# A change to a kernel

A Trainium2 kernel in raw Bass. Each change is traced through the code before it is run; then its result is given, and at the end why.

## The inputs

From the reference program:

~~~python
D_MODEL = 1024
BATCH = 1
SEQ = 512
DEPTH = 2
CHUNK = 64
Q_BLOCK = 128
RMS_EPS = 1e-6
ROPE_THETA = 500000.0
MLA_ROPE_THETA = 10000.0
MACARON_WEIGHT = 0.5
N_MOD = 9
D_FF = 2816
FOX_HEADS = 8
FOX_HD = 64
FOX_GATE_BIAS = 3.0
DSA_HEADS = 8
DSA_HD = 64
DSA_ROT = DSA_HD // 4
IDX_HEADS = 4
IDX_HD = 64
IDX_ROT = IDX_HD // 4
DSA_TOPK_MAX = 256
MLA_HEADS = 8
MLA_NOPE = 128
MLA_ROPE = 64
MLA_V = 128
MLA_Q_LORA = 384
MLA_KV_LORA = 256
MLA_DOWN = MLA_Q_LORA + MLA_KV_LORA + MLA_ROPE
HYB_SIZES = (FOX_HEADS * FOX_HD, FOX_HEADS * FOX_HD, FOX_HEADS * FOX_HD, FOX_HEADS,
             DSA_HEADS * DSA_HD, DSA_HEADS * DSA_HD, DSA_HEADS * DSA_HD,
             IDX_HEADS * IDX_HD, IDX_HEADS, IDX_HD)
HYB_IN = sum(HYB_SIZES)
HYB_OUT = FOX_HEADS * FOX_HD + DSA_HEADS * DSA_HD
N_EVEN = (DEPTH + 1) // 2
N_ODD = DEPTH // 2
D_FF_2 = 4 * D_MODEL
EPS = 1e-6
NEG_BIG = -1e30
M_HEADS = 4
M_DIM = D_MODEL // 16
M_WIDTH = M_HEADS * M_DIM
M_CONV = 4
M_CHUNK = 128
def setup_inputs(seed=0):
    out = dict(first_inputs(seed))
    for name, value in second_inputs(seed + 1).items():
        if name != "x":
            out[name + "_2"] = value
    return out
def setup_inputs(seed=0):
    import zlib
    import numpy as np
    out = dict(_drawn_inputs(seed))
    spreads = {}
    factors = {'norm_g': 5.083,
     'fox_b_f': 3.504,
     'mla_q_norm': 8.0,
     'mla_kv_norm': 8.0,
     'mlstm_norm_g_2': 8.0,
     'diff_q_norm_g_2': 7.515,
     'diff_k_norm_g_2': 7.57,
     'diff_subln_g_2': 4.37,
     'hgrn_lb_param_2': 3.283,
     'hgrn_norm_g_2': 8.0}
    for name, (base, spread) in spreads.items():
        noise = np.random.default_rng([zlib.crc32(name.encode()), seed]).standard_normal(out[name].shape)
        drawn = base * np.exp(spread * noise) if base else spread * noise
        out[name] = __import__('jax').numpy.asarray(drawn.astype(out[name].dtype))
    for name, factor in factors.items():
        out[name] = (out[name] * factor).astype(out[name].dtype)
    return out
~~~

## The kernel

This version passes the check below. Parts that the changes do not touch are left out, as marked.

~~~python
import math
from contextlib import ExitStack
import numpy as np
import concourse.bass as bass
from concourse import mybir
F32 = mybir.dt.float32
F32R = mybir.dt.float32r
I32 = mybir.dt.int32
U32 = mybir.dt.uint32
ALU = mybir.AluOpType
ACT = mybir.ActivationFunctionType
AX = mybir.AxisListType
P = 128
T = 512
NB = T // P
D = 1024
DC = D // P
FF = 2816
FC = FF // P
FF2 = 4 * D
FC2 = FF2 // P
DEPTH = 2
N_MOD = 9
# ... lines 24 to 32 left out
RING = 4
SLAB = 16 * P
UP0 = 8
# ... lines 36 to 38 left out
N_ADA = DEPTH * N_MOD * D // 256
# ... lines 40 to 56 left out
def slab_loop(eng, n, body, chains=(), unroll=RING, peel=None):
    peel = n % unroll if peel is None else min(peel, n)
    for r in range(peel):
        body(r, 0)
    turns = (n - peel) // unroll
    done = peel
    if turns >= 2:
        for ch, per in chains:
            ch.enter(per * unroll)
        with eng.Fori(0, turns) as it:
            for ch, _ in chains:
                ch.it = it
            for u in range(unroll):
                body(peel + u, it)
        for ch, _ in chains:
            ch.leave(turns)
        done += turns * unroll
    for r in range(done, n):
        body(r, 0)
class Chain:
    def __init__(self, eng, sem):
        self.eng, self.sem, self.n = eng, sem, 0
        self.it, self.per, self.base = None, 0, 0
# ... lines 80 to 84 left out
        self.it = None
    def __call__(self, ins):
        self.n += 1
        ins.then_inc(self.sem, 1)
        self.eng.wait_ge(self.sem, self.n if self.it is None else self.it * self.per + self.n)
class Place:
    def __init__(self, eng, sems):
        self.eng, self.sems = eng, sems
        self.slab = self.group = self.ada = 0
# ... lines 94 to 100 stand in the diff
        self.seen[name] = self.seen.get(name, 0) + n
        self.eng.wait_ge(self.sems(name), self.seen[name])
    def passed(self, name, n=1):
        self.seen[name] = self.seen.get(name, 0) + n
    def groups_taken(self):
# ... lines 106 to 113 left out
class Fresh:
    def __init__(self, high, first, late=0):
        self.high, self.first, self.late = high, first, late
def at(value, it, per):
    return value if isinstance(it, int) else it * per + value
# ... lines 119 to 122 left out
XQ, XK, XO, AQ, AK, HQ, HF, HG, GI, GF, XV, AV, HV, SP = 0, 2, 4, 6, 10, 14, 16, 18, 20, 21, 22, 24, 28, 30
def build(nc, x, small, consts, consts2, pos, adab, w, out):
    with ExitStack() as ctx:
        sems = {}
        def s(name):
            if name not in sems:
                sems[name] = ctx.enter_context(nc.semaphore(name))
            return sems[name]
        place = {}
        def sb(name, shape, dt=F32):
            place[name] = -(-place.get("end", nc.sbuf_base) // 32) * 32
            place["end"] = place[name] + 4 * int(np.prod(shape[1:]))
            assert place["end"] <= nc.sbuf_usable_end, (name, place["end"], nc.sbuf_usable_end)
            return nc.alloc_sbuf_tensor_at(name, shape, dt, offset=place[name])
        def over(name, shape, base, chunk=0):
            return nc.alloc_sbuf_tensor_at(name, shape, F32R, offset=place[base] + 4 * T * chunk)
        h = sb("h", [P, DC, T])
        u = sb("u", [P, DC, T])
        big = sb("big", [P, 32, T])
        wk = sb("wk", [P, 6, T])
        tabs = sb("tabs", [P, 4, T])
        ring = sb("ring", [P, RING, SLAB])
        S = sb("S", [P, 2, T])
        E = sb("E", [P, 4, T])
        ET = sb("ET", [P, 2, T])
        ada_in = sb("ada_in", [P, 2, DC * 256])
        ada_acc = sb("ada_acc", [P, 256])
        cst = sb("cst", [P, NCONST])
        sm = sb("sm", [P, NSMALL])
        mod = sb("mod", [P, N_ADA * 2])
        modb = sb("modb", [P, N_ADA * 2])
        gain = sb("gain", [P, DC])
        gate = sb("gate", [P, DC])
        tmp = sb("tmp", [P, 2, 2 * T])
        rt = sb("rt", [P, T])
        rstd = sb("rstd", [P, T])
        sq = sb("sq", [P, 2, T])
        st = sb("st", [P, 64])
# ... lines 161 to 166 stand in the diff
        u_hi2 = over("u_hi2", [P, DC, T], "wk")
        w_lo = over("w_lo", [P, RING, SLAB], "ring")
        w_hi = over("w_hi", [P, 2, SLAB], "S")
        big_r = over("big_r", [P, 32, T], "big")
        posi = big[:, 24, :].bitcast(I32)
# ... lines 172 to 174 left out
        LP = [ctx.enter_context(nc.psum_tensor(f"LP{i}", [P, 2, T], F32)) for i in range(2)]
        XBS = ctx.enter_context(nc.psum_tensor("XB", [P, 4, T], F32))
        XB = [XBS[:, i, :] for i in range(4)]
# ... lines 178 to 188 left out
        def mix_col(i, b=None, n=1):
            return ada_acc[:, 0:32] if b is None else ada_acc[:, 8 * b + i:8 * b + i + n]
        em_cols, mem_cols = ada_acc[:, 32:48], ada_acc[:, 48:64]
# ... lines 192 to 206 left out
        def cc(name, a=0, n=None):
            t, (o, wd) = (cst, COFF[name]) if name in COFF else (cst2, COFF2[name])
            return t[:, o + a:o + (wd if n is None else a + n)]
# ... lines 210 to 228 left out
        def ones_row(rows, n=T):
            return cc("ones", 0, 1)[rows, :].to_broadcast([rows.stop - rows.start, n])
        def sp_(name, a=0, n=1):
            return sm[:, SOFF[name][0] + a:SOFF[name][0] + a + n]
        def blk(b):
            return slice(b * P, (b + 1) * P)
        def half(i):
            return slice(64 * (i % 2), 64 * (i % 2) + 64)
# ... lines 237 to 242 left out
        def ffn_order(up, down, ada, more=0):
            return [(up + "a", FC // 2, DC * 256, ada, 1), (down + "a", DC, FC // 2 * P, more, 1),
                    (up + "b", FC // 2, DC * 256, ada, 1), (down + "b", DC, FC // 2 * P, 0, 1)]
        ORDER = ffn_order("gu00", "dn00", FC // 2, 2)
        ORDER += [("hyb", 10, DC * 256, 0, 1), ("hybv", 4, DC * 256, 0, 1), ("hybo", 4, DC * 256, 0, 1)]
        ORDER += ffn_order("gu01", "dn01", FC // 2) + ffn_order("gu10", "dn10", FC // 2)
# ... lines 249 to 251 left out
        for l in range(DEPTH):
            ORDER += [(f"in{l}", 11, DC * 256, 0, 1), (f"inv{l}", 4, DC * 256, 0, 1), (f"wo{l}", 4, DC * 256, 0, 1)]
            for part in "ab":
                ORDER += [(f"up{l}{part}", 8, DC * 256, 0, 1), (f"down{l}{part}", DC, 16 * P, 0, 1)]
        WIDTH = {name: (n, width, ada) for name, n, width, ada, _ in ORDER}
# ... lines 257 to 274 left out
                return big_r[:, c:c + 4, :].rearrange("p a b -> p (a b)")[:, 0:width]
            return w_hi[:, q % 2, 0:width]
        def mixed_high(name, c):
            if name == "hybo":
                return big_r[:, FQ + c if c < 4 else DQ + c - 4, :]
            return big_r[:, QN + c if name == "mlao" else AV + c, :]
# ... lines 281 to 286 stand in the diff
            return 4 if pl.slab == 0 or name in ("up0a", "up1a") else n_ada if 0 < n_ada < n else None
        SLAB_ORDER = {"hyb": HYB_ORDER, "in0": IN_ORDER, "in1": IN_ORDER}
        def ada_home(a):
            if a < FIRST:
                return big[:, 4 * a:4 * a + 4, :].rearrange("p a b -> p (a b)")
            return ada_in[:, a % 2, :]
# ... lines 293 to 300 left out
        def _(sp):
            pl = Place(sp, s)
            def load_ada(a, it):
                if a < FIRST:
                    sp.dma_start(ada_home(a), w["ada"][a]).then_inc(s(f"ada_first{a}"), 16)
                    return
                if a >= FIRST + 2:
                    sp.wait_ge(s("ada_summed"), at(a - 1, it, RING))
                src = w["ada"][a] if isinstance(it, int) else w["ada"][it * RING + a]
# ... lines 310 to 325 left out
            sp.dma_start(modb[:, :], adab).then_inc(s("bias_in"), 16)
# ... lines 327 to 331 left out
            load_ada(UP0, 0)
            consts2_at = "gu11a"
            for name, n, width, _, _ in ORDER:
                n_ada = beside(pl, name)
                if name == consts2_at:
                    sp.wait_ge(s("ada_summed"), N_ADA)
                    sp.dma_start(cst2[:, 0:NCONST2], consts2).then_inc(s("const2_in"), 16)
                def load(k, it):
                    slab = pl.slab + k
                    if slab >= RING:
                        sp.wait_ge(s("lin_done"), at(slab - RING + 1, it, RING))
                        src = w[name][SLAB_ORDER[name][k] if name in SLAB_ORDER else k] if isinstance(it, int) \
                            else w[name][it * RING + k]
                        sp.dma_start(ring[:, slab % RING, 0:width], src).then_inc(s(f"w_in{slab % RING}"), 16)
                    if n_ada == n or k < n_ada:
                        load_ada(UP0 + 1 + pl.ada + k, it)
                slab_loop(sp, n, load, peel=peeled(pl, name, n, n_ada))
                pl.slab += n
                pl.ada += n_ada
            for c in range(DC):
                g = GROUPS - DC + c
                sp.wait_ge(s(f"lin_taken{g % 2}"), g // 2 + 1)
                sp.dma_start(out[:, c:c + 1, :], h[:, c:c + 1, :]).then_inc(s("out_stored"), 16)
            sp.wait_ge(s("out_stored"), 16 * DC)
        @block.tensor
        def _(pe):
# ... lines 358 to 367 stand in the diff
                n_ada = beside(pl, name)
                cut = name in CUT
                def products(o, c, n_c, a, b):
                    passes = ((a[0], b[0]), (a[0], b[1]), (a[1], b[0])) if cut else ((a, b),)
                    for i, (x_, y_) in enumerate(passes):
                        last = mm(o, x_, y_, start=c == 0 and i == 0, stop=c == n_c - 1 and i == len(passes) - 1)
                    return last
                def body(k, it):
                    slab, group = pl.slab + k, pl.group + k
                    slot, p = slab % RING, group % 2
                    if group >= 2:
                        pe.wait_ge(s(f"lin_taken{p}"), at(group // 2, it, RING // 2))
                    if cut:
                        if BESIDE[pl.cut + k]:
                            pe.wait_ge(s("wo_cut"), wo_cuts(pl.cut + k))
                        else:
                            pe.wait_ge(s("w_cut"), at(normal_cuts(pl.cut + k), it, RING))
                        high, rest = w_high(pl.cut + k, width), w_lo[:, slot, 0:width]
                    else:
                        pe.wait_ge(s(f"w_in{slot}"), at(16 * (slab // RING + 1), it, 16))
                    r = ring[:, slot, 0:width]
                    def weights(cols):
                        return (high[:, cols], rest[:, cols]) if cut else r[:, cols]
                    def tokens_of(c, b):
                        return tuple(x_[:, blk(b)] for x_ in src(c)) if cut else src(c)[:, blk(b)]
                    if kind == "down":
                        for c in range(width // P):
                            last = products(LP[p][:, 0, :], c, width // P, weights(blk(c)), src(c))
                    elif kind == "fm" and k == 0 and fresh is not None:
                        n_c = width // 256
                        def cols(c, f):
                            return slice(c * 256 + f * P, c * 256 + f * P + P)
                        for c in range(n_c):
                            pe.wait_ge(s("u_high"), fresh.first + c + 1)
                            for f in range(2):
                                mm(LP[p][:, f, :], high[:, cols(c, f)], fresh.high[:, c, :], start=c == 0, stop=False)
                                mm(LP[p][:, f, :], rest[:, cols(c, f)], fresh.high[:, c, :], start=False, stop=False)
                        if fresh.late:
                            total_sum(fresh.late)
                        for c in range(n_c):
                            pe.wait_ge(s("u_ready"), fresh.first + c + 1)
                            for f in range(2):
                                last = mm(LP[p][:, f, :], high[:, cols(c, f)], u_lo[:, c, :], start=False,
                                          stop=c == n_c - 1)
                    elif kind == "fm":
                        for c in range(width // 256):
                            for f in range(2):
                                last = products(LP[p][:, f, :], c, width // 256,
                                                weights(slice(c * 256 + f * P, c * 256 + f * P + P)), src(c))
                            if amid and c == width // 512 - 1:
                                amid(k)
                    else:
                        for b in range(NB):
                            for c in range(width // 256):
                                last = products(LPF[p][:, b * 256:(b + 1) * 256], c, width // 256,
                                                tokens_of(c, b), weights(slice(c * 256, (c + 1) * 256)))
                    last.then_inc(s("lin_done"), 1)
                    if k == 0 and fresh is not None and fresh.late:
# ... lines 426 to 437 stand in the diff
                    pe.wait_ge(s("rt_ready"), pl.norm)
                for i in range(2 if late == 2 else 1):
                    pl.got("seconds_summed" if i else "squares_summed")
                    for b in range(NB):
                        mm(XB[1][:, 4 * i + b:4 * i + b + 1], square_home(0, late, i)[:, blk(b)], cc("ones", 0, 1),
                           start=b == 0 and i == 0, stop=False)
                if pl.wo:
                    pl.got("h_squared", DC - 1)
                    for b in range(NB):
                        mm(XB[1][:, b:b + 1], square_home(DC - 2, late)[:, blk(b)], cc("ones", 0, 1), start=False, stop=False)
                for i in range(2 if late == 2 else 1):
                    pl.got("seconds" if i else "h_squared", 1 if pl.wo else DC)
                    for b in range(NB):
                        last = mm(XB[1][:, 4 * i + b:4 * i + b + 1], square_home(DC - 1, late, i)[:, blk(b)],
                                  cc("ones", 0, 1), start=False, stop=b == NB - 1 and i == (late == 2))
# ... lines 453 to 455 left out
            def spread(late=0):
                pe.wait_ge(s("rstd_ready"), pl.norm)
                if late == 2:
                    for b in range(NB):
                        mm(XB[3][:, blk(b)], first4[:, b:b + 1].to_broadcast([P, P]), cc("ident"))
                for b in range(NB):
                    last = mm(XB[0][:, blk(b)], root4(b).to_broadcast([P, P]), cc("ident"))
# ... lines 463 to 486 left out
            def hidden_src(n, per=1):
                first, high, low = pl.low, big_r[:, 0:n, :], big_r[:, n:2 * n, :]
                pl.low += n // per
                used = set()
                def src(c):
                    if c // per not in used:
                        used.add(c // per)
                        pe.wait_ge(s("h_cut"), first + c // per + 1)
                    return high[:, c, :], low[:, c, :]
                return src
            def ffn(up, down):
                src, fresh = norm(u_hi1, up == "gu00")
# ... lines 499 to 506 stand in the diff
                    if pl.rope + i >= 2:
                        pe.wait_ge(s("rope_done"), pl.rope + i - 1)
                    mm(XB[1 + (pl.rope + i) % 2][:, :], weights, big[:, c, :]).then_inc(s("rot_done"), 1)
                pl.rope += len(chunks)
            def diff_attention(l, score, val, beside):
                n_units = DIFF_H * NB
                u0, p0, h0 = 2 * l * n_units, pl.prob, pl.head
                for n in range(n_units + 3):
# ... lines 515 to 522 left out
                    if 0 <= n - 2 < n_units:
# ... lines 524 to 527 left out
                        for b in range(qb + 1):
                            last = pe.transpose(XB[3][:, blk(b)], wk[:, 4 + i % 2, blk(b)], cc("ident"))
# ... lines 530 to 540 left out
                pl.prob += n_units
                pl.head += DIFF_H
            def attention(heads, score, val, hd):
# ... lines 544 to 546 left out
                if pl.rope:
                    pe.wait_ge(s("rope_done"), pl.rope)
                u0, p0, h0 = pl.unit, pl.prob, pl.head
# ... lines 550 to 580 left out
            for a in range(UP0):
# ... lines 582 to 596 left out
                last.then_inc(s("ada_summed"), 1)
# ... lines 598 to 611 left out
            def spread_gates(first, banks):
                if first == 0:
                    pl.got("cum_ready")
                    pe.wait_ge(s("rope_done"), pl.rope)
                for i, bank in enumerate(banks):
                    if first + i >= 2:
                        pe.wait_ge(s("cum_taken"), first + i - (1 if first < 4 else 0))
# ... lines 619 to 648 left out
            def duo_attention(pairs, scores, val, beside=None):
                n_steps = pairs * NB
                for n in range(n_steps + 3):
# ... lines 652 to 667 left out
                    if n >= 3:
                        k, (g, qb) = pl.duo + n - 3, divmod(n - 3, NB)
                        if qb == 0 and pl.head + g >= 2:
                            pe.wait_ge(s("o_taken"), pl.head + g - 1)
# ... lines 672 to 680 left out
            pe.wait_ge(s("rope_done"), pl.rope)
# ... lines 682 to 699 left out
            pe.wait_ge(s("o_taken"), pl.head)
# ... lines 701 to 705 left out
            first = pl.group
# ... lines 707 to 749 left out
            pe.wait_ge(s("o_taken"), pl.head)
# ... lines 751 to 754 left out
            for l in range(DEPTH):
                src, fresh = late_norm(twice=l == 0)
                first = pl.group
# ... lines 758 to 934 left out
                pe.wait_ge(s("o_taken"), pl.head)
# ... lines 936 to 947 left out
                def out_products(k, chunks):
                    slab, group = pl.slab + k, pl.group + k
                    slot, p = slab % RING, group % 2
# ... lines 951 to 957 left out
                    for c in chunks:
                        u_high, u_rest = src(c)
                        for f in range(2):
                            o, cols = LP[p][:, f, :], slice(c * 256 + f * P, c * 256 + f * P + P)
# ... lines 962 to 994 left out
        def _(act):
# ... lines 996 to 998 left out
            def high(q, it=0):
                slab, width = CUT_SLABS[q]
                slot = slab % RING
                act.wait_ge(s(f"w_in{slot}"), at(16 * (slab // RING + 1), it, 16))
                if q >= 2:
                    act.wait_ge(s("lin_done"), at(CUT_SLABS[q - 2][0] + 1, it, RING))
                f(w_high(q, width), ring[:, slot, 0:width], ACT.Copy).then_inc(s("w_high"), 1)
            def high_quarter(q, i):
                slab, width = CUT_SLABS[q]
                slot = slab % RING
                act.wait_ge(s(f"w_in{slot}"), 16 * (slab // RING + 1))
                f(quarter(w_high(q, width), i), quarter(ring[:, slot, :], i), ACT.Copy).then_inc(s("wo_high"), 1)
# ... lines 1011 to 1105 left out
            def ffn(l, j, up, down, per=1):
# ... lines 1107 to 1111 left out
                for part in "ab":
                    g0, s0 = pl.group, pl.slab
                    def silu(k, it):
                        act.wait_ge(s("lin_done"), at(s0 + k + 1, it, RING))
# ... lines 1116 to 1197 left out
            f(csil[:, :], sp_("cond", 0, DC), ACT.Silu).then_inc(s("cond_ready"), 1)
# ... lines 1199 to 1218 left out
            def take_gates(first, banks):
                for i, bank in enumerate(banks):
                    act.wait_ge(s("cum_spread"), first + i + 1)
                    f(cum_tile(first + i), bank[:, :], ACT.Copy).then_inc(s("cum_taken"), 1)
# ... lines 1223 to 1248 left out
            first = pl.group
            def latent_square(k, it):
# ... lines 1251 to 1255 left out
                f(o, LP[(first + k) % 2][:, 0:n, :], ACT.Square).then_inc(s("latent_squared"), 1)
# ... lines 1257 to 1275 left out
            for l in range(DEPTH):
                late_rms(sp_("norm1", l * DC, DC) if l else gain, twice=l == 0)
                first = pl.group
# ... lines 1279 to 1281 left out
                def squares_of(k, it):
                    if 1 <= k < 5:
                        act.wait_ge(s("lin_done"), pl.slab + k + 1)
                        c = 22 + 2 * ((k - 1) % 2)
                        f(big[:, c:c + 2, :], LP[(first + k) % 2][:, :, :], ACT.Square).then_inc(s("qk_squared"), 1)
# ... lines 1287 to 1352 left out
                def beside_maps(n):
# ... lines 1354 to 1362 left out
                    if n == 16:
                        square_head(2, wk[:, 2, :])
                        act.wait_ge(s("probs_done"), pl.prob + DIFF_H * NB - 1)
                        memory_exp(0)
                diff_attention(l, beside_maps)
                act.wait_ge(s("probs_done"), pl.prob)
# ... lines 1369 to 1394 left out
                for part in "ab":
                    g0 = pl.group
                    pl.low += 8
                    def square(k, it):
                        p = (g0 + k) % 2
                        act.wait_ge(s(f"lin_taken{p}"), at((g0 + k) // 2 + 1, it, RING // 2))
# ... lines 1401 to 1404 left out
        def _(gp):
            pl = Place(gp, s)
            def rest(q, it=0):
                slab, width = CUT_SLABS[q]
                gp.wait_ge(s("w_high"), at(normal_cuts(q), it, RING))
# ... lines 1410 to 1431 left out
            def low_hidden(n, per):
                g0, first = pl.group, pl.low
                pl.low += n // per
                def take(k, it):
                    p = (g0 + k) % 2
                    gp.wait_ge(s("h_high"), at(first + k + 1, it, RING))
# ... lines 1438 to 1500 left out
            def turn(chunks, t, home=S):
                for i, c in enumerate(chunks):
                    k = pl.rope + i
# ... lines 1504 to 1507 left out
                pl.rope += len(chunks)
            ffn("gu00", "dn00")
            first_input()
            def rope(k, it):
# ... lines 1512 to 1517 left out
            layer("hyb", rope)
# ... lines 1519 to 1521 left out
            ffn("gu10", "dn10")
# ... lines 1523 to 1529 left out
            for l in range(DEPTH):
# ... lines 1531 to 1547 left out
                weights_only()
                for part in "ab":
                    layer(f"up{l}{part}", low_hidden(16, 2))
                    layer(f"down{l}{part}", last=part == "b")
        @block.vector
        def _(dve):
# ... lines 1554 to 1560 stand in the diff
                else:
                    dve.wait_ge(s(f"ada_in{a % 2}"), at(16 * (a // 2 - FIRST // 2 + 1), it, 16 * RING // 2))
                    wv, done = ada_in[:, a % 2, :], "ada_summed"
                part = XB[2][:, 0:256]
                if 1 < a <= UP0:
                    dve.wait_ge(s("ada_acc"), sum(b < a for b in by_dve))
                elif a > UP0:
                    dve.wait_ge(s("ada_summed"), at(a, it, RING))
                link(ts(part, wv[:, 0:256], csil[:, 0:1], None, ALU.mult))
                for c in range(1, DC):
                    if c == DC - 1 and 1 < a < UP0:
# ... lines 1572 to 1589 stand in the diff
                def one(k, it):
                    if before:
                        before(k)
# ... lines 1593 to 1608 stand in the diff
            def root_total():
                dve.wait_ge(s("rt_ready"), pl.norm + 1)
                pl.norm += 1
                dve.reciprocal(root4(0, NB), rt4).then_inc(s("rstd_ready"), 1)
            def quarter_rest(q, i):
                slab, width = CUT_SLABS[q]
                pl.got("wo_high")
                ins = tt(quarter(w_lo[:, slab % RING, :], i), quarter(ring[:, slab % RING, :], i),
                         quarter(w_high(q, width), i).bitcast(F32), ALU.subtract)
                if i == 3:
                    ins.then_inc(s("wo_cut"), 1)
# ... lines 1620 to 1636 left out
            def scale_in(dst, gains, high=None, shift=None, rooted=False):
# ... lines 1638 to 1642 left out
                for c in range(DC):
                    stt(dst[:, c, :], h[:, c, :], gains[:, c:c + 1], XB[0][:, :], ALU.mult, ALU.mult)\
                        .then_inc(s("u_scaled"), 1)
                for c in range(DC) if high is not None else ():
                    pl.got("u_high")
                    full, part = u[:, c, :], high[:, c, :].bitcast(F32)
                    if shift is None:
                        ins = tt(u_lo[:, c, :], full, part, ALU.subtract)
                    else:
                        ins = stt(u_lo[:, c, :], full, mod[:, shift + c:shift + c + 1], part, ALU.add, ALU.subtract)
                    ins.then_inc(s("u_ready"), 1)
                pl.tu += DC
            def late_input(gains, twice=False):
# ... lines 1656 to 1663 left out
                if twice:
                    link(dve.reciprocal(first4, rt4))
                    link(tt(mean4, first4, first4, ALU.mult))
                    stt(mean4, XB[1][:, NB:2 * NB], 1.0 / D, mean4, ALU.mult, ALU.mult).then_inc(s("second_mean"), 1)
# ... lines 1668 to 1678 left out
            def ada_ready(n):
                dve.wait_ge(s("ada_done"), n)
# ... lines 1681 to 1688 left out
            def cut_hidden(k, it, p, first, per, product):
                if first + k >= 2:
                    dve.wait_ge(s("h_cut"), at(first + k - 1, it, RING))
                o = tmp[:, p, (2 - per) * T:2 * T].rearrange("p (a b) -> p a b", a=per)
                product(o).then_inc(s(f"lin_taken{p}"), 1)
                dve.wait_ge(s(f"lin_taken{p}"), at((pl.group + k) // 2 + 1, it, RING // 2))
                ts(big_r[:, dyn(big, k, it, per, per), :], o, 1.0, None, ALU.mult).then_inc(s("h_high"), 1)
            def hidden(k, it, p):
                dve.wait_ge(s("silu_done"), at(pl.silu + k + 1, it, RING))
                cut_hidden(k, it, p, pl.low, 1, lambda o:
                           tt(o, tmp[:, p, 0:T].unsqueeze(1), LP[p][:, 1:2, :], ALU.mult))
            def position_table(i):
# ... lines 1701 to 1709 left out
                for freq, quarter in ((("invf16", 0), ("invf16", 1), ("invf64", 0), ("invf64", 1))[i],):
# ... lines 1711 to 1715 left out
                    link(stt(x1, x2, -C1, x1, ALU.mult, ALU.add))
                    link(stt(x1, x2, -C2, x1, ALU.mult, ALU.add))
                    link(stt(x1, x2, -C3, x1, ALU.mult, ALU.add))
# ... lines 1719 to 1721 left out
            def second_block_constants():
# ... lines 1723 to 1728 left out
                link(dve.tensor_copy(selw[:, 21:22], cc("ones", 0, 1)))
                link(dve.tensor_copy(sel8.rearrange("p (i t) -> p i t", t=64),
                                     cc("ident", 0, 8)[0:8, :].unsqueeze(2).to_broadcast([8, 8, 64])))
                lb = sp_("lb", 0, 4)
                link(tt(st[:, 16:18], lb[:, 0:2], lb[:, 2:4], ALU.max))
                for l in range(DEPTH):
                    ins = tt(st[:, 18 + 2 * l:20 + 2 * l], lb[:, 2 * l:2 * l + 2], st[:, 16:18], ALU.subtract)
                ins.then_inc(s("lb_shifted"), 1)
# ... lines 1737 to 1752 left out
                pl.got("lam_exp")
                for l in range(DEPTH):
                    init = 0.8 - 0.6 * math.exp(-0.3 * l)
                    link(tt(st[:, 50 + l:51 + l], st[:, 47 + 2 * l:48 + 2 * l], st[:, 46 + 2 * l:47 + 2 * l], ALU.subtract))
                    link(ts(st[:, 50 + l:51 + l], st[:, 50 + l:51 + l], -init, None, ALU.add))
# ... lines 1758 to 1764 stand in the diff
                    stt(o, LP[p][:, 0:1, :], g, o, ALU.mult, ALU.add).then_inc(s(f"lin_taken{p}"), 1)
                def add_and_table(k, it, p):
                    add(k, it, p)
                    if 1 <= k < 5:
                        position_table(k - 1)
                for part in "ab":
# ... lines 1771 to 1778 stand in the diff
                        mod_gate(l, j, 0.5)
                    take(down + part, add_and_table if up + part == "gu00a" else add)
            def residual(l, j, name):
                mod_gate(l, j, 1.0)
                def add(k, it, p):
                    for i in range(2):
                        c = 2 * k + i
                        ins = stt(h[:, c, :], LP[p][:, i, :], gate[:, c:c + 1], h[:, c, :], ALU.mult, ALU.add)
                    ins.then_inc(s(f"lin_taken{p}"), 1)
                take(name, add, lambda k: squares_before(k, False))
                pl.wo = True
            def plain(dst0):
                def body(k, it, p):
                    ts(big[:, bass.ds(it * 2 * RING + 2 * k + dst0, 2) if not isinstance(it, int)
                           else slice(dst0 + 2 * k, dst0 + 2 * k + 2), :], LP[p][:, :, :],
# ... lines 1794 to 1801 left out
            def turn(chunks, t, sines=wk, cosines=S):
                for i, c in enumerate(chunks):
                    k = pl.rope + i
# ... lines 1805 to 1808 left out
                pl.rope += len(chunks)
                dve.wait_ge(s("rope_done"), pl.rope)
            def diff_attention(l, dst, lam, beside):
                n_units = DIFF_H * NB
                u0, p0, h0 = 2 * l * n_units, pl.prob, pl.head
# ... lines 1814 to 1876 left out
            def duo_attention(pairs, bias, dst, beside=None):
                n_steps = pairs * NB
                def out_of(g):
                    dve.wait_ge(s("pv_duo"), pl.duo + (g + 1) * NB)
                    dve.tensor_copy(u[:, dst + g, :], LP[0][:, (pl.head + g) % 2, :]).then_inc(s("o_taken"), 1)
# ... lines 1882 to 1915 left out
            dve.wait_ge(s("ada_summed"), UP0)
            tt(mod[:, 0:2 * UP0], XB[3][:, 0:2 * UP0], modb[:, 0:2 * UP0], ALU.add).then_inc(s("ada_done"), UP0)
# ... lines 1918 to 1921 left out
            def gates_high():
# ... lines 1923 to 1926 left out
                stt(hyb_row(2), hyb_row(0), -1.0, hyb_row(0), ALU.mult, ALU.max).then_inc(s("gate_abs"), 1)
# ... lines 1928 to 1932 left out
            def index_sums(first):
                for n in range(first, first + 2):
# ... lines 1935 to 1938 left out
                    if i == 0:
                        ins = ts(sc, idx_bank(n), iwc, None, ALU.mult)
                    else:
                        ins = stt(sc, idx_bank(n), iwc, sc, ALU.mult, ALU.add)
                    ins.then_inc(s("idx_used"), 1)
# ... lines 1944 to 2022 left out
            def latents(k, it, p):
                pl.got("latent_squared")
                for i, (c, g) in enumerate((((0, sp_("q_norm", 0)), (1, sp_("q_norm", 1))),
                                            ((2, sp_("q_norm", 2)), (3, sp_("kv_norm", 0))),
                                            ((4, sp_("kv_norm", 1)), (KR, 1.0)))[k]):
                    ins = ts(big[:, c, :], LP[p][:, i, :], g, None, ALU.mult)
                ins.then_inc(s(f"lin_taken{p}"), 1)
# ... lines 2030 to 2075 left out
            for l in range(DEPTH):
# ... lines 2077 to 2079 left out
                def gates_begin():
# ... lines 2081 to 2084 left out
                    stt(gate_row(4), gate_row(3), -1.0, gate_row(3), ALU.mult, ALU.max).then_inc(s("gate_abs"), 1)
# ... lines 2086 to 2110 left out
                def recurrence_gates():
                    pl.got("h_sig")
                    for cp in range(2):
                        c = 2 * l + cp
                        lbc, olb = st[:, 34 + c:35 + c], st[:, 38 + c:39 + c]
                        ins = ts(big[:, HF + cp, :], big[:, HF + cp, :], olb, lbc, ALU.mult, ALU.add)
                    ins.then_inc(s("h_f"), 1)
                    for cp in range(2):
                        c = 2 * l + cp
                        ins = ts(big[:, SP + cp, :], big[:, SP + cp, :], st[:, 38 + c:39 + c], None, ALU.mult)
                    ins.then_inc(s("h_k"), 1)
# ... lines 2122 to 2126 left out
                def exponents(step):
                    b, p = 1 << (step - 1), 2 * (step % 2)
                    Bv, X = (t.rearrange("p c (j i b) -> p (c j) i b", i=2, b=b)
# ... lines 2130 to 2132 left out
                    tt(X[:, :, 1, :], Bv[:, :, 1, :], ref, ALU.subtract).then_inc(s("x_ready"), 1)
                def take_level(step):
                    for cp in range(2):
# ... lines 2136 to 2139 left out
                        if step == 0:
                            ins = tt(ad, m, bk, ALU.mult)
                        else:
                            dve.wait_ge(s("level_taken"), k - 1)
                            ins = dve.copy_predicated(ad, m.bitcast(U32), bk)
                        ins.then_inc(s("level_taken"), 1)
                def conv(c):
# ... lines 2147 to 2151 left out
                    for d in (1, 2, 3):
                        ins = stt(y[:, d:T], xx[:, 0:T - d], tap[3 - d], y[:, d:T], ALU.mult, ALU.add)
                        if d < 3:
                            link(ins)
                    ins.then_inc(s("conv_raw"), 1)
# ... lines 2157 to 2212 left out
                def far_taken(n):
                    if n == 1:
                        pl.got("far_mm")
                        for cp in range(2):
                            o = OD[cp].rearrange("p j (i t) -> p j i t", t=P)[:, :, 0:6:5, :]
                            i = LP[1][:, :, 256 * cp:256 * cp + 256].rearrange("p j (i t) -> p j i t", t=P)
                            ins = dve.tensor_copy(o, i)
                        ins.then_inc(s("far_taken"), 1)
# ... lines 2221 to 2288 left out
                stt(mem_cols, XB[3][:, 0:16], 1.0 / P, mem_cols, ALU.mult, ALU.add).then_inc(s("num_rows"), 1)
# ... lines 2290 to 2304 left out
                def square(k, it, p):
                    if pl.low + k >= 2:
                        dve.wait_ge(s("h_cut"), at(pl.low + k - 1, it, RING))
                    o = tmp[:, p, :].rearrange("p (a b) -> p a b", a=2)
                    stt(o, LP[p][:, :, :], 0.0, over_two(R), ALU.max, ALU.mult).then_inc(s(f"lin_taken{p}"), 1)
                    dve.wait_ge(s("silu_done"), at(pl.silu + k + 1, it, RING))
                    ts(big_r[:, dyn(big, k, it, 2, 2), :], o, 1.0, None, ALU.mult).then_inc(s("h_high"), 1)
# ... lines 2312 to 2383 left out
def kernel(**inp):
# ... lines 2385 to 2388 left out
    def put(name, v, at=0, rows=P):
# ... lines 2390 to 2409 left out
    for l in range(DEPTH):
        for j in range(2):
            g, up, dn = (a[k][l, j] for k in ("ffn_w_gate", "ffn_w_up", "ffn_w_down"))
# ... lines 2413 to 2431 left out
    for l in range(DEPTH):
# ... lines 2433 to 2438 left out
        for i, part in enumerate("ab"):
            at = slice(i * FF2 // 2, (i + 1) * FF2 // 2)
# ... lines 2441 to 2453 left out
        return nc.dram_tensor(name, arr.shape, mybir.dt.from_np(arr.dtype), kind="ExternalInput").ap()
# ... lines 2455 to 2460 left out
    got = r.results[0]["out"]
    return np.ascontiguousarray(got.transpose(1, 0, 2).reshape(D, T).T)[None]
~~~

## The check

Each version is built for the chip and then run in the instruction-level simulator with its race detector on. The run must end, and the outputs must be finite and agree with the reference within bounds. A version can fail by a data race, a semaphore race, a deadlock, NaN or inf, wrong values, a read of memory that it has not written, or a refusal by the build. The simulator fills memory that was never written with NaN and refuses most reads of bytes that still belong to an earlier tile.

## Change 1, to the kernel above

~~~diff
--- before.py
+++ after.py
@@ -94,7 +94,8 @@
         self.cut = 0
         self.low = 0
         self.norm = self.sq = self.silu = self.tu = self.ur = 0
-        self.rope = self.unit = self.prob = self.head = self.duo = 0
+        self.rope = self.unit = self.prob = self.head = self.duo = self.slot = 0
+        self.cols = UP0
         self.wo = False
         self.seen = {}
     def got(self, name, n=1):
@@ -161,6 +162,8 @@
         stat = sb("stat", [P, 4, 4])
         csil = sb("csil", [P, DC])
         tokw = sb("tokw", [P, 4 * NB])
+        quads = sb("quads", [P, 32])
+        ada_cols = sb("ada_cols", [P, 14 * 8])
         u_lo = over("u_lo", [P, DC, T], "u")
         Z = nc.alloc_sbuf_tensor_at("Z", [P, 4, T], F32, offset=place["rt"])
         u_hi1 = over("u_hi1", [P, DC, T], "big", 28)
@@ -281,6 +284,10 @@
         def beside(pl, name):
             n, _, ada = WIDTH[name]
             return min(ada, N_ADA - (UP0 + 1) - pl.ada) if ada else 0
+        def ada_batch(pl):
+            first, end = pl.cols, UP0 + pl.ada + (UP0 + 1 + pl.ada == N_ADA)
+            pl.cols = end
+            return first, end - first
         def peeled(pl, name, n, n_ada):
             if name in SLAB_ORDER:
                 return n
@@ -358,10 +365,11 @@
             pl = Place(pe, s)
             def mm(o, lhsT, rhs, start=True, stop=True):
                 return pe.matmul(o, lhsT=lhsT, rhs=rhs, start=start, stop=stop)
-            def ada_sum(a, it):
-                pe.wait_ge(s("ada_summed"), at(a + 1, it, RING))
-                for f in range(2):
-                    last = mm(XB[3][:, f:f + 1], ada_acc[:, f * P:(f + 1) * P], cc("ones", 0, 1))
+            def ada_columns(a, n):
+                pe.wait_ge(s("ada_summed"), a + n)
+                cols = ada_cols[:, 0:8 * n].rearrange("p (i j) -> p i j", j=4)
+                for j in range(4):
+                    last = mm(XB[3][32 * j:32 * j + 32, 0:2 * n], quads[:, :], cols[:, :, j])
                 last.then_inc(s("ada_col"), 1)
             def linear(name, kind, src, after=None, fresh=None, amid=None):
                 n, width, _ = WIDTH[name]
@@ -426,12 +434,12 @@
                         spread(fresh.late)
                     if after:
                         after(k)
-                    if n_ada == n or k < n_ada:
-                        ada_sum(UP0 + pl.ada + k, it)
                 slab_loop(pe, n, body, peel=peeled(pl, name, n, n_ada))
                 pl.slab += n
                 pl.group += n
                 pl.ada += n_ada
+                if n_ada and kind == "fm":
+                    ada_columns(*ada_batch(pl))
                 pl.cut += n if cut else 0
             def total_sum(late=0):
                 if pl.norm:
@@ -499,8 +507,6 @@
                 linear(up + "a", "fm", src, fresh=fresh)
                 linear(down + "a", "down", hidden_src(FC // 2))
                 linear(up + "b", "fm", src)
-                if up == "gu10":
-                    ada_sum(N_ADA - 1, 0)
                 linear(down + "b", "down", hidden_src(FC // 2))
             def rotate(chunks, weights):
                 for i, c in enumerate(chunks):
@@ -1554,7 +1560,7 @@
             pl = Place(dve, s)
             link = Chain(dve, s("vector_chain"))
             tt, ts, stt = dve.tensor_tensor, dve.tensor_scalar, dve.scalar_tensor_tensor
-            def ada_acc_(a, it, amid=None):
+            def ada_acc_(a, it, amid=None, slot=0):
                 by_dve = [b for b in range(UP0) if b not in DIRECT]
                 if a < UP0:
                     wv, done = first_ada(dve, a), "ada_acc"
@@ -1572,18 +1578,23 @@
                         dve.wait_ge(s("ada_summed"), max(b for b in by_dve if b < a) + 1)
                     if amid and c == DC // 2:
                         amid()
-                    ins = stt(part if c < DC - 1 else ada_acc[:, :], wv[:, c * 256:(c + 1) * 256], csil[:, c:c + 1],
-                              part, ALU.mult, ALU.add)
-                    if c < DC - 1:
+                    ins = stt(ada_acc[:, :] if c == DC - 1 and a < UP0 else part, wv[:, c * 256:(c + 1) * 256],
+                              csil[:, c:c + 1], part, ALU.mult, ALU.add)
+                    if c < DC - 1 or a >= UP0:
                         link(ins)
+                if a >= UP0:
+                    turned = XB[2][:, 256:512]
+                    link(dve.transpose(turned, part))
+                    o = ada_cols[:, dyn(ada_cols, slot, it, 8, 8)]
+                    ins = dve.tensor_reduce(o, turned.rearrange("p (j t) -> p j t", t=32), AX.X, ALU.add)
                 ins.then_inc(s(done), 1)
-            def ada_take(a, it):
-                dve.wait_ge(s("ada_col"), at(a + 1 - UP0, it, RING))
-                if isinstance(it, int):
-                    o, b = mod[:, 2 * a:2 * a + 2], modb[:, 2 * a:2 * a + 2]
-                else:
-                    o, b = (t[:, bass.ds(it * 2 * RING + 2 * a, 2)] for t in (mod, modb))
-                tt(o, XB[3][:, 0:2], b, ALU.add).then_inc(s("ada_done"), 1)
+            def ada_take(a, n):
+                pl.got("ada_col")
+                cols = slice(2 * a, 2 * (a + n))
+                tt(mod[:, cols], XB[3][:, 0:2 * n], modb[:, cols], ALU.add).then_inc(s("ada_done"), n)
+                if a + n < N_ADA:
+                    dve.wait_ge(s("ada_summed"), a + n + 1)
+                    link(dve.tensor_copy(ada_cols[:, 0:8], ada_cols[:, 8 * n:8 * n + 8]))
             def take(name, body, before=None):
                 n = WIDTH[name][0]
                 n_ada = beside(pl, name)
@@ -1593,16 +1604,17 @@
                     dve.wait_ge(s("lin_done"), at(pl.slab + k + 1, it, RING))
                     body(k, it, (pl.group + k) % 2)
                     if n_ada == n or k < n_ada:
-                        ada_take(UP0 + pl.ada + k, it)
-                        a = UP0 + 1 + pl.ada + k
-                        if a < N_ADA or not isinstance(it, int):
-                            ada_acc_(a, it)
-                slab_loop(dve, n, one, chains=[(link, DC - 1)] if n_ada == n else (),
+                        ada_acc_(UP0 + 1 + pl.ada + k, it, slot=pl.slot + k)
+                slab_loop(dve, n, one, chains=[(link, DC + 1)] if n_ada == n else (),
                           peel=peeled(pl, name, n, n_ada))
                 pl.cut += n if name in CUT else 0
                 pl.slab += n
                 pl.group += n
                 pl.ada += n_ada
+                pl.slot += n_ada
+                if n_ada and n == FC // 2:
+                    ada_take(*ada_batch(pl))
+                    pl.slot = 1
             def dyn(t, k, it, step, n):
                 a = step * k
                 return slice(a, a + n) if isinstance(it, int) else bass.ds(it * step * RING + a, n)
@@ -1758,7 +1770,11 @@
             def ffn(l, j, up, down):
                 mod_in(l, j)
                 if up == "gu00":
+                    link(tt(quads[:, :], cc("ident", 0, 32), cc("ident", 32, 32), ALU.add))
+                    link(tt(quads[:, :], quads[:, :], cc("ident", 64, 32), ALU.add))
+                    link(tt(quads[:, :], quads[:, :], cc("ident", 96, 32), ALU.add))
                     ada_acc_(UP0, 0)
+                    pl.slot = 1
                 def add(k, it, p):
                     at_ = dyn(h, k, it, 1, 1)
                     o, g = h[:, at_, :], gate[:, at_]
@@ -1771,8 +1787,6 @@
                     take(up + part, hidden)
                     pl.silu += FC // 2
                     pl.low += FC // 2
-                    if up + part == "gu10b":
-                        ada_take(N_ADA - 1, 0)
                     if up + part == "gu11a":
                         second_block_constants()
                     if part == "a":
~~~

### Trace

1. The hunks, in order:
   - Place gains `slot` and `cols = UP0`.
   - SBUF gains `quads` [P,32] and `ada_cols` [P,112].
   - `ada_batch` gives (first, count) and moves `pl.cols`.
   - PE: `ada_columns` replaces `ada_sum`. It makes four matmuls into XB[3] partitions 32j..32j+31, columns 0:2n, with one `ada_col` increment.
   - PE `linear` makes that call once per "fm" linear that has ada work. The extra call in gu10 goes.
   - DVE `ada_acc_`: from a = 8 on, the sum stays in XB[2][:,0:256], is transposed into XB[2][:,256:512], and is reduced into eight columns of `ada_cols`.
   - DVE `ada_take` takes a batch and copies the spare slot to slot 0.
   - DVE `take`: chain count DC+1, slots advanced, one take per 11-slab linear.
   - DVE `ffn` builds `quads` and sets slot 1. The gu10b take goes.

2. Batches. N_ADA = 2·9·1024/256 = 72, and `beside` caps `pl.ada` at 63. After gu00a `pl.ada` is 11, so the batch is 8..18 (n=11). dn00a adds 2 and gu00b adds 11, giving 24 and the batch 19..31 (n=13). gu01a gives 32..42, gu01b 43..53 and gu10a 54..64. gu10b has min(11, 63−57) = 6, so `pl.ada` = 63, the extra term is 1, the end is 72, and the batch is 65..71 (n=7). PE selects by kind "fm" and DVE by `n == FC // 2`. dn00a has n=8 and kind "down", so both skip it. The two sides agree.

3. Do the slots match? Sum 8 is in slot 0. gu00a computes 9..19 into slots 1..11, and slot 11 (sum 19) is copied from columns 88:96 to 0:8. dn00a uses slots 1,2 and `pl.slot` becomes 3. gu00b uses 3..13, ending at column 112, exactly the width. Sum 32 is in slot 13 and n=13 copies 104:112. In gu10b sums 66..71 take slots 1..6, so seven slots are live and no copy follows. `take` adds to `pl.slot` before `ada_take`, then resets it to 1. No index leaves the tile.

4. Dynamic trips. gu00b peels 11%4 = 3, then runs two turns of four. `dyn(ada_cols, slot, it, 8, 8)` gives it·32 + 8·slot. For k=3, slot 6: column 48 at it=0 and 80 at it=1, which is slot 10 for k=7. For k=6 at it=1: 72+32 = 104, slot 13. gu10b peels 6 and its remaining five form one turn, so it is unrolled. The removed guard `a < N_ADA` is not missed: the largest a is 9+57+5 = 71.

5. Chain count. Each a ≥ 8 links the first `ts`, seven `stt` (c=1..7) and the transpose, which makes 9; the reduce increments `ada_summed` instead. DC+1 = 9, and `ch.enter(per * unroll)` takes 36 per turn. The `hidden` body has no link. The quads links and the slot copy lie outside the loop. For a < 8 the condition leaves the old count.

6. Is the arithmetic the same sum? The 32×32 block transpose makes turned[32r+s, 32t+v] = part[32r+v, 32t+s]. The reduce over v gives o[32r+s, t], t = 4f+j. `quads` has a one where p mod 32 = m, since it is the sum of four column groups of the identity. The matmul for j gives out[32j+m, i] = Σ_r cols[32r+m, i, j], with i = 2·slot+f from column 8·slot+4f+j. That is the full partition sum for output 32j+m, and `mod[:, 2a:2(a+n)]` takes i in order.

7. Operands. The reads and writes in XB[2] are fp32, one PSUM tensor input each. The Trainium skill's VectorE page gives the 32×32 block transpose; its table names SBUF as the destination, while the PSUM page allows VectorE 4-byte writes. Whether the builder takes PSUM on both sides is not shown. The matmuls have K=128, M=32, N≤26, with outputs starting at 0, 32, 64, 96, as the skill's TensorE page requires for column tiles. Each clears `has_written` bits only in its own quadrant, and each is complete alone. The argument order of `tensor_reduce` cannot be compared with any printed call.

8. Can PE read columns too early? It waits for `ada_summed` ≥ a+n, 19 for the first batch. PE raises eight during the first sums and each DVE reduce adds one, so 19 means sum 18 is stored. Second batch: 32 means sum 31, slot 12. Slot 0 comes from the copy, whose link wait precedes the later reduces. Slot 13 may still be written then, but the matmuls read only 0:104.

9. Can DVE overwrite columns still being read? `pl.got("ada_col")` stands before the copy and every later slot write. The increment is on the last matmul, and matmuls complete in program order by the skill's TensorE page. The copy's source is awaited with `a + n + 1`: 20 for sum 19, correct.

10. XB[3] between batches: DVE reads it in `ada_take`; the next write there by `ada_columns` waits for a later DVE reduce's increment, behind that read on the FIFO queue. The linked copy and later sums stand between. The first take at UP0 also precedes these sums. In XB[2], a new `ts` waits `ada_summed` ≥ a, so the previous reduce has finished reading `turned`; the transpose follows linked instructions.

11. Does a circular wait arise? PE at the end of gu00a needs sum 18, made beside k=9 after its `lin_done`, already issued. DVE then needs `ada_col`, which PE issues next. SP's wait of a−1 is still fed singly by `ada_summed`. For gu10b, PE waits 72, made beside k=5. No cycle.

12. Is modulation ready when used? Each of nine parts is four sums. The gate in gu00 needs 12 and has 19; the hyb mixer needs up to 24 and has 32; gu01 needs 32 at its start and has 32, its gate 36 with 43. gu10 needs 44 with 54; the last parts have 72. The dn00a postponement hurts none of these.

13. `quads` reads `ident` after `mod_in`. `scale_in` there reads XB[0], made by PE from `ident`, so the constant load is ordered before it, assuming the left-out `mod_in` calls it. PE reads `quads` behind `ada_summed`, raised after the links. The growth is 128+448 = 576 bytes; NCONST and NSMALL are left out, so no total can be formed.

14. Weighing: every printed count, slot and wait closes. The riskiest new access is PE's read of `ada_cols` against DVE's reuse of slots, closed by `pl.got("ada_col")` before the copy. What remains is builder acceptance of the transpose and reduce forms, and the unseen space total. The forecast is a pass.

Verdict before the run: it passes the check (chance of passing: 82 in 100).

### Result

The version passed the check. It also gave the right result on a Trainium2 chip.

## Why change 1 passed

A near version failed with a data race:

~~~text
RaceCondition: Single-core race (core 0)
READ(ada_cols_75) without proper synchronization with prior op WRITE(ada_cols_75) which is DVE instruction #212, but this READ is only synchronized with DVE instructions through #211.
Prior Instruction I-19827 : DVE TensorReduce wait:S[vector_chain]>=154 out=[dt.float32@ada_cols_75_set+88:[[112, 128], [1, 8]]] in=[dt.float32@XB_set+1280:[[2048, 128], [32, 8], [1, 32]]] op=AluOpType.add axis=AxisListType.X  update:S[ada_summed]++1
Current Instruction I-19830 : DVE TensorCopy out=[dt.float32@ada_cols_75_set:[[112, 128], [1, 8]]] in=[dt.float32@ada_cols_75_set+88:[[112, 128], [1, 8]]]  update:S[vector_chain]++1
~~~

From that version to this one:

~~~diff
--- before.py
+++ after.py
@@ -1594,4 +1594,5 @@
                 tt(mod[:, cols], XB[3][:, 0:2 * n], modb[:, cols], ALU.add).then_inc(s("ada_done"), n)
                 if a + n < N_ADA:
+                    dve.wait_ge(s("ada_summed"), a + n + 1)
                     link(dve.tensor_copy(ada_cols[:, 0:8], ada_cols[:, 8 * n:8 * n + 8]))
             def take(name, body, before=None):
~~~

The easiest place to break was the hand-over of the spare slot in `ada_take`. The last reduce of a batch ends with `ins.then_inc(s(done), 1)`, which raises `ada_summed`, not `vector_chain`. No `link` therefore waits for it.

The near version lacked only `dve.wait_ge(s("ada_summed"), a + n + 1)`. Its message names the `TensorReduce` writing `ada_cols` at +88 and the `TensorCopy` reading those eight columns. That is slot 11 with n = 11, the size of the first batch. The reduce updates `ada_summed`, and the copy was synchronized only through #211, one instruction short of #212.

`pl.got("ada_col")` could not close this. PE had waited only for `ada_summed` ≥ 19, which means sum 18, while the copy reads sum 19. The added line waits for 8 + 11 + 1 = 20, the value that this reduce produces.

The deciding rule comes from the message and from the Trainium skill's VectorE page: for the race detector a VectorE read after a VectorE write needs a wait or an explicit drain, because the DRAIN after each op does not make it safe. In the other direction, `pl.got("ada_col")` keeps DVE from overwriting columns before PE has read them. This version also gave the right result on the chip; the near version on a chip is not run.

The trace in hindsight. The forecast was right. Step 9 decided it: it named the copy's source and recounted `a + n + 1` as 20 for sum 19, the line that the near version lacks. Step 8 fixed the other half, that PE's wait for 19 covers sum 18 only. The pass settles the doubts left open: that the build takes a transpose with PSUM on both sides and the `tensor_reduce` form (step 7), and that 576 more bytes per partition fit (step 13). Step 13 rested on the left-out body of `mod_in` for the order of the `ident` load, and step 8 partly on left-out lines around PE's first eight increments of `ada_summed`.

To carry over. When a change makes one VectorE instruction copy what an earlier VectorE instruction wrote, find which semaphore count shows that write done and check that the reader waits for it, or for the reply of an engine that waited for it, or that an explicit drain stands between. Of the waiting engine's own writes, a wait on another engine's reply covers only those which that other engine's waits had covered.
